# A change to a kernel

A Trainium2 kernel in raw Bass for eight cores. Each change is traced through the code before it is run; then its result is given, and at the end why.

## The inputs

From the reference program:

~~~python
D_MODEL = 1024
BATCH = 1
SEQ = 1024
DEPTH = 1
HG_HEADS = 4
HG_DK = 128
HG_DV = 128
HG_W = HG_HEADS * HG_DK
HG_VW = HG_HEADS * HG_DV
HG_CHUNK = 64
SB_HEADS = 8
SB_DH = 64
SB_W = SB_HEADS * SB_DH
DA_HEADS = 4
DA_DH = 64
DA_DV = 2 * DA_DH
DA_QK = DA_HEADS * 2 * DA_DH
DA_W = DA_HEADS * DA_DV
REL_BUCKETS = 32
REL_MAX_DIST = 128
D_FF = 2816
CONV_W = 3
Q_BLOCK = 128
N_BRANCH = 3
RMS_EPS = 1e-6
IN_SPLITS = (HG_W, HG_W, HG_VW, HG_VW,
             SB_W, SB_W, SB_W,
             DA_QK, DA_QK, DA_W,
             N_BRANCH * D_MODEL)
IN_WIDTH = sum(IN_SPLITS)
kernel_name = 'hybrid_hgrn2_stickbreak_diffattn_block'
_drawn_inputs = setup_inputs
def setup_inputs(seed: int = 0) -> dict:
    key = jax.random.key(seed)
    ks = jax.random.split(key, 18)
    def nrm(k, shape, scale):
        return jax.random.normal(k, shape, jnp.float32) * scale
    ff2 = 2 * D_FF
    return {
        'x': nrm(ks[0], (BATCH, SEQ, D_MODEL), 1.0),
        'attn_norm_w': 1.0 + nrm(ks[1], (DEPTH, D_MODEL), 0.05),
        'w_in': nrm(ks[2], (DEPTH, D_MODEL, IN_WIDTH), D_MODEL ** -0.5),
        'hgrn_lower_bounds': nrm(ks[3], (DEPTH, HG_W), 0.5),
        'hgrn_onorm_w': 1.0 + nrm(ks[4], (DEPTH, HG_DV), 0.05),
        'w_hgrn_out': nrm(ks[5], (DEPTH, HG_VW, D_MODEL), HG_VW ** -0.5),
        'w_sb_out': nrm(ks[6], (DEPTH, SB_W, D_MODEL), SB_W ** -0.5),
        'diff_lambda': nrm(ks[7], (DEPTH, 4, DA_DH), 0.1),
        'diff_onorm_w': 1.0 + nrm(ks[8], (DEPTH, DA_DV), 0.05),
        'w_diff_out': nrm(ks[9], (DEPTH, DA_W, D_MODEL), DA_W ** -0.5),
        'rel_bias': nrm(ks[10], (REL_BUCKETS, DA_HEADS), 0.5),
        'w_out': nrm(ks[11], (DEPTH, D_MODEL, D_MODEL), D_MODEL ** -0.5),
        'ffn_norm_w': 1.0 + nrm(ks[12], (DEPTH, D_MODEL), 0.05),
        'w_up': nrm(ks[13], (DEPTH, D_MODEL, ff2), D_MODEL ** -0.5),
        'conv_w': nrm(ks[14], (DEPTH, CONV_W, ff2), CONV_W ** -0.5),
        'conv_b': nrm(ks[15], (DEPTH, ff2), 0.01),
        'w_down': nrm(ks[16], (DEPTH, D_FF, D_MODEL), D_FF ** -0.5),
        'final_norm_w': 1.0 + nrm(ks[17], (D_MODEL,), 0.05),
    }
def setup_inputs(seed=0):
    import zlib
    import numpy as np
    out = dict(_drawn_inputs(seed))
    spreads = {}
    factors = {'hgrn_onorm_w': 3.697, 'conv_b': 8.0, 'diff_onorm_w': 3.813, 'ffn_norm_w': 3.15}
    for name, (base, spread) in spreads.items():
        noise = np.random.default_rng([zlib.crc32(name.encode()), seed]).standard_normal(out[name].shape)
        drawn = base * np.exp(spread * noise) if base else spread * noise
        out[name] = __import__('jax').numpy.asarray(drawn.astype(out[name].dtype))
    for name, factor in factors.items():
        out[name] = (out[name] * factor).astype(out[name].dtype)
    return out
~~~

## The kernel

This version passes the check below. Parts that the changes do not touch are left out, as marked.

~~~python
from contextlib import ExitStack
import math
import numpy as np
import concourse.bass as bass
from concourse import mybir
F32 = mybir.dt.float32
F32R = mybir.dt.float32r
I32 = mybir.dt.int32
ALU = mybir.AluOpType
ACT = mybir.ActivationFunctionType
AX = mybir.AxisListType
CORES = 8
P = 128
S = 1024
D = 1024
KT = D // P
HALF = 512
NT = S // P
HALO = 2
NQ = P + HALO
OWN = slice(HALO, NQ)
HEADS = 4
DH = 64
BT = 512 // P
LEVELS = 7
STEPS = LEVELS + 1
FT = 2816 // P
DOWN_LAG = 3
EPS = 1e-6
NEG = -1e30
CAUSAL = 3 * NEG
EXP_CAP = 40.0
QK_SCALE = DH ** -0.5
HG_SCALE = P ** -0.5
LAM_INIT = 0.8 - 0.6 * math.exp(0.0)
BUCKETS, MAX_DIST = 32, 128
EXP_LN = "natural_log_exp_and_others"
CHUNK = P
CHUNKS = S // CHUNK
X_SLOTS = 5
NORM_DVE = 4
SUMS_DVE = 3
PARTIAL = 2
ROWS_AT = 6
PAST = S - P
ASC = S + 1
DESC = 2 * P - 1
ROW = ASC + DESC
HG, SB, DA = range(3)
W_IN = {"hq": 0, "hf": 4, "hv": 8, "hg": 12, "sq": 16, "sk": 20, "sv": 24, "dq": 28, "dk": 32, "dv": 36, "gate": 40}
SLOTS, LATE_SLOTS = 4, 3
RAW_SLOTS, W_RAW, K_RAW, V_RAW, A_RAW = 9, 8, 8, 1, 4
BANKS = 4
IN_FLIGHT = 12
DMA_SCRATCH = 1024
def mlp_sequence():
    out = []
    for f in range(FT + DOWN_LAG):
        ups = [("up", (f, 0)), ("up", (f, 1))] if f < FT else []
        downs = [("down", (f - DOWN_LAG,))] if f >= DOWN_LAG else []
        out += downs + ups if f == FT - 1 else ups + downs
    return out
def make_units():
    units = [("in", W_IN["hv"] + i) for i in range(4)]
    units += [("in", W_IN[w] + i) for w in ("hq", "hg", "hf") for i in range(4)]
    units += [("in", W_IN["sv"] + i) for i in range(4)]
    units += [("in", W_IN[w] + i) for i in range(4) for w in ("sq", "sk")]
    units += [("in", W_IN[w] + i) for w in ("dv", "dk", "dq") for i in range(4)]
    units += [("in", W_IN["gate"] + i) for i in range(3 * KT)]
    units += [("branch", b, j) for b in range(3) for j in range(KT // 2)]
    units += [("out", d) for d in range(KT)]
    for kind, args in mlp_sequence():
        units.append(("up", args[0] + FT * args[1]) if kind == "up" else ("down", args[0]))
    return units
UNITS = make_units()
AT = {u: n for n, u in enumerate(UNITS)}
def make_groups():
    groups = []
    add = lambda kind, args, unit, parts=KT: groups.append((kind, args, AT[unit], parts))
    values = lambda b, w: [add("V", (b, g, i), ("in", W_IN[w] + 2 * g)) for g in range(2) for i in range(NT)]
    col = lambda w, u: ("in", W_IN[w] + u)
    for q in range(CHUNKS):
        for half in range(2):
            add("V", (HG, half, q), ("in", W_IN["hv"] + 2 * half))
    for w, kind in (("hq", "Q"), ("hg", "G")):
        for u in range(4):
            add(kind, (HG, u), col(w, u))
    for u in range(4):
        for h in range(2):
            add("F", (u, h), col("hf", u))
    values(SB, "sv")
    for u in range(4):
        if u == 0:
            add("Q", (SB, u), col("sq", u))
        add("K", (SB, u, 0), col("sk", u))
        if u:
            add("Q", (SB, u), col("sq", u))
        add("K", (SB, u, 1), col("sk", u))
    values(DA, "dv")
    for u in range(4):
        for h in range(2):
            add("K", (DA, u, h), col("dk", u))
    for u in range(4):
        add("Q", (DA, u), col("dq", u))
    for n in range(3 * KT):
        add("gate", (n,), col("gate", n))
    for b in range(3):
        for d in range(KT):
            add("y", (b, d), ("branch", b, d // 2), BT)
    for d in range(KT):
        add("out", (d,), ("out", d))
    for f in range(FT):
        for i in range(2):
            add("up", (f, i), ("up", f + FT * i))
    return groups
GROUPS = make_groups()
GROUP_AT = {(kind, args): g for g, (kind, args, _, _) in enumerate(GROUPS)}
def last_unit(g, part):
    kind, args, unit, parts = GROUPS[g]
    if kind == "V":
        return 2 if args[2] == NT - 1 and part == parts - 1 else 0
    if kind in ("F", "K"):
        return 1 if args[-1] == 1 and part == parts - 1 else 0
    if kind == "y":
        return 1 if args[1] % 2 == 1 and part == parts - 1 else 0
    return 1 if part == parts - 1 else 0
def used_events():
    at = {AT["down", f]: ("down_ps", f + 1) for f in range(FT)}
    for g, (_, _, unit, parts) in enumerate(GROUPS):
        for i in range(last_unit(g, parts - 1)):
            at[unit + i] = ("done", g + 1)
    return at
USED = used_events()
assert len(USED) == len(UNITS)
def is_split(n):
    kind, *args = UNITS[n]
    parts = ("hv", "hf", "sv", "sk", "dv", "dk")
    return kind == "down" or (kind == "in" and any(W_IN[w] <= args[0] < W_IN[w] + 4 for w in parts))
SPLITS = [n for n in range(len(UNITS)) if is_split(n)]
SPLIT_OF = {n: i for i, n in enumerate(SPLITS)}
LATE = SPLIT_OF[AT["down", 0]]
def before(i):
    size, first = (SLOTS, 0) if i < LATE else (LATE_SLOTS, LATE)
    return SPLITS[i - size] if i - size >= first else None
def hi_by(i):
    return "act" if i >= LATE or i == 2 else "pool"
def lo_by(i):
    return "dve" if i < SLOTS else "pool"
def count_to(by, engine, i):
    return sum(by(m) == engine for m in range(i + 1))
def is_plain(g):
    return GROUPS[g][0] == "V" and GROUPS[g][1][0] != SB
HI_GROUPS = [g for g, group in enumerate(GROUPS) if group[0] in "VK" and not is_plain(g)]
def make_order():
    order = []
    state = {"split": 0, "used": 0, "part": 0, "hi": 0}
    waiting = []
    def parts_of(*names, together=1):
        out = []
        for first in range(0, len(names), together):
            block = names[first:first + together]
            counts = [1 if name[0] == "down" else GROUPS[GROUP_AT[name]][3] for name in block]
            for part, name in [(part, name) for part in range(counts[0]) for name in block]:
                down, parts = name[0] == "down", counts[0]
                g = None if down else GROUP_AT[name]
                steps = [("down",) + name[1] if down else ("mm", g, part)]
                state["part"] += KT if down else 1
                state["used"] += 1 if down else last_unit(g, part)
                at = state["split"]
                if state["part"] - state["hi"] >= HI_GAP and at < len(SPLITS):
                    if state["used"] > (AT["branch", DA, KT // 2 - 1] if before(at) is None else before(at)):
                        steps.append(("hi", at))
                        waiting.append((state["part"] + (LO_LAG if at >= LATE else 0), at))
                        state["split"] += 1
                        state["hi"] = state["part"]
                while waiting and waiting[0][0] <= state["part"]:
                    steps.append(("lo", waiting.pop(0)[1]))
                if part == parts - 1 and not down:
                    steps.insert(1 if name[0] == "out" else len(steps), ("evac", g))
                out.append(steps)
        return out
    def run(parts, between=()):
        between = list(between)
        for n, steps in enumerate(parts):
            while between and between[0][0] <= n:
                order.append(between.pop(0)[1])
            order.extend(steps)
        order.extend(step for _, step in between)
    state["split"] = SLOTS
    order.extend([("sq", 0), ("add", 0), ("hi", 0), ("hi", 1), ("sum", 0), ("root", 0), ("lo", 0), ("lo", 1), ("norm", 0),
                  ("sq", 1), ("add", 1), ("hi", 2), ("lo", 2), ("hi", 3)])
    leaving = []
    for q in range(CHUNKS):
        halves = [parts_of(("V", (HG, half, q))) for half in range(2)]
        order.extend(leaving)
        leaving = [step for steps in halves[0] + halves[1] for step in steps if step[0] == "evac"]
        halves = [[[step for step in steps if step[0] != "evac"] for steps in parts] for parts in halves]
        if q == 0:
            run(halves[0], [(2, ("sum", 1))])
            order.extend([("root", 1), ("sq", 2), ("lo", 3), ("norm", 1), ("add", 2), ("sq", 3), ("add", 3), ("own",)])
            run(halves[1])
            continue
        if q + 3 < CHUNKS:
            order.extend([("sq", q + 3), ("add", q + 3)])
        first = [(1, ("sum", 2)), (2, ("root", 2)), (2, ("norm", 2)), (6, ("sum", 3))] if q == 1 else []
        run(halves[0], first or [(1, ("sum", q + 2))] * (q + 2 < CHUNKS) + [(4, ("rows",))] * (q == ROWS_AT))
        if q + 2 < CHUNKS:
            order.extend([("root", q + 2), ("norm", q + 2)])
        run(halves[1])
    order.extend(leaving)
    order.append(("wait_start",))
    run(parts_of(*[(kind, (HG, u)) for kind in "QG" for u in range(4)]))
    order.append(("hg_gate",))
    run(parts_of(("F", (0, 0)), ("F", (0, 1))))
    for u in range(1, HEADS):
        run(parts_of(("F", (u, 0)), ("F", (u, 1))),
            [(3, ("hg_state", u - 2)), (10, ("hg_halo", u - 2))] * (u >= 2) + [(11, ("hg_turn", u - 1))])
    levels = [(24, ("hg_diag",)), (30, ("hg_prep", 0)), (34, ("hg_diag_mm",)), (38, ("hg_prep", 1))]
    for l in range(LEVELS):
        levels.append((46 + 7 * l, ("hg_mm", l)))
        if l + 2 < LEVELS:
            levels.append((46 + 7 * l, ("hg_prep", l + 2)))
    levels += [(92, ("hg_inter",)), (99, ("hg_inter_mm",)), (102, ("hg_intra_mm",)),
               (102, ("fin", HG, 0)), (110, ("fin_mm", HG)), (110, ("fin", HG, 1))]
    run(parts_of(*[("V", (SB, g, i)) for g in range(2) for i in range(NT)]),
        [(3, ("hg_state", 2)), (17, ("hg_halo", 2)), (17, ("hg_turn", 3))] + levels[:1]
        + [(27, ("hg_state", 3))] + levels[1:3] + [(37, ("hg_halo", 3))] + levels[3:])
    order.append(("sb_setup",))
    run(parts_of(("Q", (SB, 0)), ("K", (SB, 0, 0)), ("K", (SB, 0, 1))))
    for u in range(1, 4):
        run(parts_of(("K", (SB, u, 0)), ("Q", (SB, u)), ("K", (SB, u, 1))),
            [(at, ("sb", NT * (u - 1) + j)) for j, at in enumerate((2, 5, 8, 10, 16, 18, 20, 22) if u == 1 else (2, 4, 6, 9, 15, 18, 20, 22))])
    run(parts_of(*[("V", (DA, 0, i)) for i in range(NT)]),
        [(7 + 4 * j, ("sb", NT * 3 + j)) for j in range(NT + SB_TAIL)])
    run(parts_of(*[("V", (DA, 1, i)) for i in range(NT)]))
    run(parts_of(*[("K", (DA, u, h)) for u in range(4) for h in range(2)]))
    order.append(("da_load",))
    run(parts_of(*[("Q", (DA, u)) for u in range(4)]))
    da = [(4, ("da_bias",)), (5, ("da_halo", 0)), (4, ("da_halo_exp",)), (9, ("da_logits", 0, 0)), (3, ("da_halo_norm",)),
          (6, ("da_logits", 0, 1)), (4, ("da_exp", 0)), (6, ("da_halo", 1)), (10, ("da_comb", 0)), (3, ("da_halo_put",)),
          (9, ("da_turn", 0))]
# ... lines 242 to 265 left out
HI_GAP = 3
DA_FIRST, DA_REST = 24, 24
LO_LAG = 8
TRI, REST, W_EXP, W_LO, PV = 2, 3, 3, 4, 5
SB_TAIL = PV
SIG_TILES = ((0, 2 * KT), (2 * KT, 3 * KT))
NZ, NE, NS, NW = 5, 2, 3, 3
C_SLOTS = 4
SILU_LAG, A_LAG, A_HI_LAG, A_LO_LAG = 1, 1, 2, 2
MASK_COLS = 5 * P + 4 * NQ
ORDER = make_order()
def make_places():
    step_at = {}
    for at, step in enumerate(ORDER):
        step_at[step] = at
    group_end = {}
    for g, (_, _, unit, parts) in enumerate(GROUPS):
        for i in range(last_unit(g, parts - 1)):
            group_end[unit + i] = step_at["mm", g, parts - 1]
    def released(n):
        return step_at["lo", SPLIT_OF[n]] if is_split(n) else group_end[n]
    slot = 0
    free = []
    for count, at in ((RAW_SLOTS, lambda i: 0),
                      (W_RAW, lambda i: group_end[SPLITS[LATE - SLOTS + i // 2]]),
                      (K_RAW, lambda i: step_at["da_logits", HEADS - 1, 1]),
                      (V_RAW, lambda i: step_at["da_pv", HEADS - 1]),
                      (A_RAW, lambda i: step_at["evac", GROUP_AT["y", (DA, KT - 1)]])):
# ... lines 294 to 296 left out
    places, issue, last = [], [], 0
    for n in range(len(UNITS)):
        at, slot = min(free)
        free.remove((at, slot))
        last = max(last, at, step_at["norm", 2] if n == SLOTS else 0)
# ... lines 302 to 305 left out
PLACES, ISSUED_AT = make_places()
def product(eng, out, a_hi, a_lo, b_hi, b_lo, start, stop):
    eng.matmul(out, a_hi, b_hi, start=start, stop=False, skip_group_check=True)
    eng.matmul(out, a_hi, b_lo, start=False, stop=False, skip_group_check=True)
    return eng.matmul(out, a_lo, b_hi, start=False, stop=stop, skip_group_check=True)
def f32(ap):
    return ap.bitcast(F32)
def at_least(eng, sem, value):
    if value > 0:
        eng.wait_ge(sem, value)
class Sems(dict):
    def __init__(self, nc, names):
        super().__init__((name, nc.alloc_semaphore(name)) for name in names.split())
SIGNALS = """
# ... lines 320 to 332 left out
def program(nc, dram, out):
    with ExitStack() as outer:
        sem = Sems(nc, SIGNALS)
        raw_in = [nc.alloc_semaphore(f"raw_in{i}") for i in range(IN_FLIGHT)]
        x_in = [nc.alloc_semaphore(f"x_in{i}") for i in range(X_SLOTS)]
        bias_rows = nc.dram_tensor("bias_rows", [HEADS, ROW], F32).ap()
        def sb(ctx, name, shape, dt=F32):
            return ctx.enter_context(nc.sbuf_tensor(name, shape, dt))
        stay = outer
        with ExitStack() as early:
            W = sb(early, "W", [P, SLOTS, 2, KT, P], F32R)
# ... lines 344 to 361 left out
        def filler(ctx, name, columns):
            sb(ctx, name, [P, columns])
        region_a, region_b = ExitStack(), ExitStack()
        hT = sb(region_a, "hT", [P, KT, 2, S], F32R)
        with ExitStack() as plain:
            v_plain = sb(plain, "v_plain", [P, NT, 2, 4 * P])
# ... lines 368 to 446 left out
        ps = [outer.enter_context(nc.psum_tensor(f"ps{i}", [P, 2 * HALF], F32)) for i in range(4)]
        bank = lambda b: ps[b // 2][:, (b % 2) * HALF:(b % 2 + 1) * HALF]
# ... lines 449 to 452 left out
        g_of = lambda kind, *args: GROUP_AT[kind, args]
        past_k = g_of("K", DA, 3, 1) + 1
        lead = lambda ap: ap.rearrange("p h q -> p (h q)")
        halves = lambda ap, l: ap.rearrange("p (b two t) -> p b two t", two=2, t=P >> (l + 1))
# ... lines 457 to 459 left out
        def ring(i, part):
            return W[:, i % SLOTS, part] if i < LATE else W_late[:, (i - LATE) % LATE_SLOTS, part]
        def raw_of(n):
            slot = PLACES[n]
            for tiles, count in ((raw, RAW_SLOTS), (raw_w, W_RAW), (raw_k, K_RAW), (raw_v, V_RAW), (raw_a, A_RAW)):
                if slot < count:
                    return tiles[:, slot]
                slot -= count
        def raw_loaded(eng, n):
            eng.wait_ge(raw_in[n % IN_FLIGHT], 16 * (n // IN_FLIGHT + 1))
        def split_wait(eng, i):
            engine = lo_by(i)
            eng.wait_ge(s[f"lo_{engine}"], count_to(lo_by, engine, i))
        def out_wait(eng, g):
            count = sum(is_plain(n) == is_plain(g) for n in range(g + 1))
            eng.wait_ge(s["values_out" if is_plain(g) else "evacuated"], count)
        def used_wait(eng, n):
            signal, count = USED[n]
            eng.wait_ge(s[signal], count)
        def make_hi(eng, i):
            raw_loaded(eng, SPLITS[i])
            if i >= LATE and before(i) is None:
                eng.wait_ge(s["m_sum"], 2 * KT)
            if before(i) is not None:
                used_wait(eng, before(i))
        def hi_wait(eng, i):
            engine = hi_by(i)
            eng.wait_ge(s[f"hi_{engine}"], count_to(hi_by, engine, i))
        def fin_tiles(b):
            if b == HG:
                return hg_o, tmp[:, 0:HEADS], by_head(logf[:, 0:HEADS * NQ])
            return da_o[:], by_head(lg[:, 0, 0:HEADS * NQ]), by_head(lg[:, 1, 0:HEADS * NQ])
        @block.sync
        def _(sp):
            def load_x(q):
                if q >= X_SLOTS:
                    sp.wait_ge(s["hT_lo_dve"], q - X_SLOTS + 1)
                    sp.wait_ge(s["hT_lo_pool"], q - X_SLOTS + 1)
                    sp.wait_ge(s["own_ok"], 1 if q == X_SLOTS else 3)
                sp.dma_start(xr[q % X_SLOTS][:], dram["x"][q]).then_inc(x_in[q % X_SLOTS], 16)
# ... lines 500 to 518 left out
            def load_bias(u):
                if u >= 2:
                    sp.wait_ge(s["lg_ok"], 1 + 4 * (u - 1))
                src = bias_rows[u, 2:2 + PAST]
                src = bass.AP(src.tensor, src.offset, [[1, P], [1, PAST]])
                sp.dma_start(bias[:, u % 2, P:S], src).then_inc(s[f"head_in{u % 2}"], 16)
# ... lines 525 to 584 left out
        def _(pool):
            pool.memset(ones[:], 1.0).then_inc(s["ones_ok"], 1)
            def copy(out_ap, in_ap):
                return pool.tensor_scalar(out_ap, in_ap, 1.0, 0.0, ALU.mult, ALU.add)
            def split_hi(n):
                if hi_by(n) == "pool":
                    make_hi(pool, n)
                    copy(ring(n, 0), raw_of(SPLITS[n])).then_inc(s["hi_pool"], 1)
            def split_lo(n):
                if lo_by(n) == "pool":
                    hi_wait(pool, n)
                    pool.tensor_tensor(ring(n, 1), raw_of(SPLITS[n]), f32(ring(n, 0)),
                                       ALU.subtract).then_inc(s["lo_pool"], 1)
            def head_bias(u):
                pool.wait_ge(s["head_in%d" % (u % 2)], 16 * (u // 2 + 1))
                pool.tensor_tensor(bias[:, u % 2, P:S], bias[:, u % 2, P:S], pad[:, P:S], ALU.add)
                copy(bias[:, u % 2, 0:P], own_bias[:, u]).then_inc(s["pad_ok"], 1)
            for step in ORDER:
# ... lines 603 to 628 left out
                elif kind == "hg_gate":
                    pool.wait_ge(s["rows_out"], 16)
                    pool.wait_ge(s["hT_lo_dve"], CHUNKS)
                    pool.wait_ge(s["hT_lo_pool"], CHUNKS)
                    pool.memset(suffix[:, 0:P], 0.0)
                    pool.memset(suffix[:, P:P + 1], NEG)
                    pool.memset(suffix[:, P + 1:P + 2], 0.0).then_inc(s["zeroed"], 1)
                    out_wait(pool, g_of("V", HG, 1, 0))
                    copy(v_own[:], v_plain[:, 0, 0]).then_inc(s["zeroed"], 1)
                elif kind == "hg_diag":
                    pool.wait_ge(s["arg_ok"], HEADS)
                    pool.memset(suffix[:, 0:HALF], 0.0).then_inc(s["zeroed"], 1)
                elif kind == "sb_setup":
                    pool.wait_ge(s["fin_o"], 1)
# ... lines 643 to 646 left out
                elif kind == "sb":
                    k = args[0]
                    i = k - W_EXP
                    if 0 <= i < HEADS * NT:
                        pool.wait_ge(s["w_ok"], i + 1)
                        at_least(pool, s["pv_ok"], i - NW + 1)
                        copy(w_hl[:, i % NW, 0], zc[:, i % NZ]).then_inc(s["w_hi"], 1)
                    if k < HEADS * NT:
                        pool.wait_ge(s["sp_ok"], k + 1)
# ... lines 656 to 679 left out
        def _(act):
            act.preload_act_table_set(EXP_LN)
            def split_hi(n):
                if hi_by(n) == "act":
                    make_hi(act, n)
                    act.activation(ring(n, 0), raw_of(SPLITS[n]), ACT.Copy).then_inc(s["hi_act"], 1)
            def evacuate(g):
                kind, args = GROUPS[g][:2]
                ps_g = bank(g % BANKS)
                if kind == "V":
                    b, half, i = args
                    act.wait_ge(s["done"], g + 1)
                    if b == SB and i == 0:
                        act.wait_ge(s["state_ps"], 2 * half + 2)
                    if b == DA and i == 0:
                        act.wait_ge(s["pv_ok"], 2 * NT * (half + 1))
                    cols = slice(2 * P * half, 2 * P * (half + 1))
                    if b == SB and i == 0 and half == 0:
                        act.wait_ge(s["zeroed"], 2)
                    if b == SB:
                        act.activation(v[:, i, 0, cols], ps_g[:, 0:2 * P], ACT.Copy).then_inc(s["v_hi"], 1)
                    else:
                        act.activation(v_plain[:, i, 0, cols], ps_g[:, 0:2 * P], ACT.Copy).then_inc(s["values_out"], 1)
                elif kind == "K":
                    b, u, h = args
                    act.wait_ge(s["done"], g + 1)
                    if b == SB:
                        act.wait_ge(s["fin_o"], 1)
                        at_least(act, s["z_ok"], NT * (u - 1))
                    else:
                        act.wait_ge(s["pv_ok"], HEADS * NT)
                    cols = slice(HALF * h, HALF * (h + 1))
                    slot = k01[:, u % 2] if b == SB else keys(u)
                    act.activation(slot[:, 0, cols], ps_g, ACT.Copy).then_inc(s["v_hi"], 1)
                elif kind == "F":
                    u, h = args
# ... lines 716 to 718 left out
                    at_least(act, s["turned"], u)
                    act.activation(hge[:, cols], ps_g, ACT.Abs).then_inc(s["abs_ok"], 1)
                    act.wait_ge(s["abs_ok"], n + 1)
                    act.activation(hge[:, cols], hge[:, cols], ACT.Exp, scale=-1.0).then_inc(s["exp_ok"], 1)
                    act.wait_ge(s["exp_ok"], n + 1)
                    act.activation(hge[:, cols], hge[:, cols], ACT.Ln, bias=1.0).then_inc(s["lnf_ok"], 1)
                    if h == 1:
                        out_wait(act, g)
                        act.activation(f128[:, u:u + 1], logf[:, P:P + 1], ACT.Exp).then_inc(s["tiny_ok"], 1)
                        act.activation(k128[:, u:u + 1], hge[:, P:P + 1], ACT.Exp, scale=-1.0).then_inc(s["tiny_ok"], 1)
# ... lines 729 to 796 left out
            def stick(k):
                K = HEADS * NT
# ... lines 799 to 818 left out
            for step in ORDER:
# ... lines 820 to 913 left out
                elif kind == "norm3":
                    act.preload_act_table_set(EXP_LN)
                    for half in range(2):
                        cols = slice(HALF * half, HALF * (half + 1))
                        act.wait_ge(s["down_ps"], FT + half)
                        act.activation(flat(h2[:])[:, cols], T1[:, cols], ACT.Square,
                                       accum_out=ss3[:, half:half + 1]).then_inc(s["sq3_ok"], 1)
                        if half == 0:
                            act.wait_ge(s["sq3_ok"], 1)
# ... lines 923 to 932 left out
        def _(dve):
            def split_lo(n):
                if lo_by(n) == "dve":
                    hi_wait(dve, n)
                    dve.tensor_tensor(ring(n, 1), raw_of(SPLITS[n]), f32(ring(n, 0)),
                                      ALU.subtract).then_inc(s["lo_dve"], 1)
            def evacuate(g):
                kind, args = GROUPS[g][:2]
                ps_g = bank(g % BANKS)
                if is_plain(g):
                    return
                if kind == "V" or kind == "K":
                    dve.wait_ge(s["v_hi"], HI_GROUPS.index(g) + 1)
                    if kind == "V":
                        b, half, i = args
                        cols = slice(2 * P * half, 2 * P * (half + 1))
                        dst, src, ps_g = v[:, i, 1, cols], v[:, i, 0, cols], ps_g[:, 0:2 * P]
                    else:
                        b, u, h = args
                        cols = slice(HALF * h, HALF * (h + 1))
                        slot = k01[:, u % 2] if b == SB else keys(u)
                        dst, src = slot[:, 1, cols], slot[:, 0, cols]
                    dve.tensor_tensor(dst, ps_g, f32(src), ALU.subtract).then_inc(s["evacuated"], 1)
                elif kind == "F":
                    log_gates(g, *args)
                elif kind == "up":
                    up(2 * args[0] + args[1])
                else:
# ... lines 961 to 963 left out
                    elif kind == "G":
                        dve.tensor_copy(sg[:, args[1]], ps_g[:, 0:NQ]).then_inc(s["evacuated"], 1)
                    elif kind == "gate":
                        dve.tensor_copy(sig[:, args[0]], ps_g[:, 0:NQ]).then_inc(s["evacuated"], 1)
                    elif kind == "y":
                        merge(g, *args)
                    else:
                        d = args[0]
                        if d == 0:
                            dve.wait_ge(s["x_own_in"], 32)
                            dve.wait_ge(s["m_sum"], 2 * KT)
                        dve.tensor_tensor(x2[:, d], ps_g[:, 0:NQ], x_own[:, d], ALU.add).then_inc(s["evacuated"], 1)
            def queries(g, b, u):
                ps_g = bank(g % BANKS)
                if b == HG:
                    dve.tensor_scalar(q4[:, u], ps_g[:, OWN], HG_SCALE, None, ALU.mult)
                    dve.tensor_scalar(q_halo[:, u], ps_g[:, 0:HALO], HG_SCALE, None, ALU.mult).then_inc(s["evacuated"], 1)
                elif b == SB:
                    dve.wait_ge(s["q_hi"], 2 * u + 2)
# ... lines 983 to 1027 left out
                dve.tensor_tensor(target, banks, sig[:, 2 * p:2 * p + 2], ALU.mult).then_inc(s["evacuated"], 2)
# ... lines 1029 to 1031 left out
            def tile_pair(p):
                return (tmp[:, 0:2], tmp[:, 2:4], y_pair[:])[p % 3]
            def add_pair(p):
                b, d = divmod(2 * p, KT)
                if p >= KT // 2:
                    out_wait(dve, g_of("y", b, d) + 1)
                    at_least(dve, s["m_sum"], 2 * p - 2 * KT + 2)
                    dve.tensor_tensor(m[:, d:d + 2], m[:, d:d + 2], tile_pair(p), ALU.add).then_inc(s["m_sum"], 2)
# ... lines 1040 to 1060 left out
            def keep(n):
                dve.wait_ge(s["step_ps"], n + 1)
                if n == 0:
                    dve.wait_ge(s["zeroed"], 3)
                    dve.wait_ge(s["levels_in"], 16)
                at_least(dve, s["keep_ok"], n)
                mask = LEVELS if n == 0 else n - 1
                dve.copy_predicated(score, levels[:, mask:mask + 1].to_broadcast([P, HEADS, P]),
                                    by_head(bank(4 + n % 2))).then_inc(s["keep_ok"], 1)
# ... lines 1070 to 1100 left out
            def stick(k):
                K = HEADS * NT
# ... lines 1103 to 1119 left out
            def negate_max(u):
                dve.wait_ge(s["lg_ok"], 1 + 4 * u + 4)
                dve.tensor_tensor(mx, half_mx[:, 0], half_mx[:, 1], ALU.max).then_inc(s["mx_ok"], 1)
                dve.wait_ge(s["mx_ok"], u + 1)
                dve.tensor_scalar(nm, mx, -1.0, None, ALU.mult).then_inc(s["nm_ok"], 1)
            def difference(u):
                n = 5 + 3 * u
                dve.wait_ge(s["p_ok"], 1 + 2 * u + 2)
                dve.reciprocal(rs, sm).then_inc(s["comb_ok"], 1)
                dve.wait_ge(s["comb_ok"], n)
                dve.tensor_tensor(rl, rs[:, 1:2], neg_lam, ALU.mult).then_inc(s["comb_ok"], 1)
                dve.tensor_scalar(lg[:, 0], lg[:, 0], rs[:, 0:1], None, ALU.mult).then_inc(s["comb_ok"], 1)
                dve.wait_ge(s["comb_ok"], n + 2)
                dve.scalar_tensor_tensor(out=lg[:, 0], in0=lg[:, 1], scalar=rl, in1=lg[:, 0], op0=ALU.mult,
                                         op1=ALU.add).then_inc(s["w_ready"], 1)
            for step in ORDER:
# ... lines 1136 to 1253 left out
                elif kind == "norm3":
                    dve.wait_ge(s["final_in"], 16)
                    for half in range(2):
                        cols = slice(HALF * half, HALF * (half + 1))
                        dve.wait_ge(s["sq3_ok"], half + 1)
                        dve.tensor_tensor(y3[:, cols], T1[:, cols], final_w[:, cols], ALU.mult).then_inc(s["yw3_ok"], 1)
                    dve.wait_ge(s["r3_ok"], 1)
# ... lines 1261 to 1263 left out
        def _(pe):
            def own_product(g, n, kt, moving, first, last):
                return pe.matmul(bank(g % BANKS)[:, 0:NQ], raw_of(n)[:, kt], moving, start=first, stop=last, skip_group_check=True)
            def part_of(g, part):
                kind, args, n, parts = GROUPS[g]
                first, last = part == 0, part == parts - 1
                ps_g = bank(g % BANKS)
                if first:
                    if g >= BANKS:
                        out_wait(pe, g - BANKS)
                    if is_split(n):
                        split_wait_all(SPLIT_OF[n] + (kind == "V"))
                    else:
                        raw_loaded(pe, n)
                if kind == "V":
                    b, half, i = args
                    if b == HG and half == 0 and first:
                        pe.wait_ge(s["hT_lo_dve"], i + 1)
                        pe.wait_ge(s["hT_lo_pool"], i + 1)
                    rows = slice(P * i, P * (i + 1))
                    slot = SPLIT_OF[n] % SLOTS
                    w_hi, w_lo = (W[:, slot:slot + 2, w, part] for w in range(2))
                    mm = product(pe, ps_g[:, 0:2 * P], hT[:, part, 0, rows], hT[:, part, 1, rows], w_hi, w_lo, first, last)
                elif kind in "FK":
                    cols = slice(HALF * args[-1], HALF * (args[-1] + 1))
                    mm = product(pe, ps_g, ring(SPLIT_OF[n], 0)[:, part], ring(SPLIT_OF[n], 1)[:, part], hT[:, part, 0, cols],
                                 hT[:, part, 1, cols], first, last)
                elif kind in ("Q", "G", "gate"):
                    if first:
                        pe.wait_ge(s["own_ok"], 3)
                    mm = own_product(g, n, part, h_own[:, part], first, last)
                elif kind == "y":
                    b, d = args
                    if first and d == 0:
                        if b == SB:
                            pe.wait_ge(s["so_hi"], 2 * HEADS)
                        else:
                            pe.wait_ge(s["fin_o"], 1 if b == HG else 2)
                    kt = BT * (d % 2) + part
                    mm = own_product(g, n, kt, oT[b][:, part], first, last)
# ... lines 1304 to 1313 left out
            def down(f):
                n, last = AT["down", f], f == FT - 1
                n = SPLIT_OF[n]
                split_wait_all(n)
                pe.wait_ge(s["a_lo"], f + 1)
                for half in range(2):
                    cols = slice(HALF * half, HALF * (half + 1))
                    w_hi, w_lo = (flat(ring(n, part))[:, cols] for part in range(2))
                    mm = product(pe, T1[:, cols], a_hl[:, f, 0], a_hl[:, f, 1], w_hi, w_lo, False, last)
                    if half == 1 or last:
                        mm.then_inc(s["down_ps"], 1)
            def split_wait_all(n):
                for k in ({n, n - 1} if n else {n}):
                    split_wait(pe, k)
            def stick(k):
                K = HEADS * NT
                if k < K:
                    u, j = divmod(k, NT)
                    if j == 0:
                        out_wait(pe, g_of("Q", SB, u))
                        pe.wait_ge(s["mask_ok"], 1)
                        out_wait(pe, g_of("K", SB, u, 1))
                    at_least(pe, s["zc_ok"], k - 1)
                    if k < 2:
# ... lines 1338 to 1362 left out
                i = k - PV
                if i >= 0:
                    u, j = divmod(i, NT)
                    pe.wait_ge(s["w_lo"], i + 1)
                    if j == 0:
                        at_least(pe, s["so_hi"], 2 * u)
                        out_wait(pe, g_of("V", SB, u // 2, NT - 1))
                    cols = slice(P * u, P * (u + 1))
                    mm = product(pe, bank(7)[:, 0:2 * NQ], v[:, j, 0, cols], v[:, j, 1, cols], w_hl[:, i % NW, 0],
                                 w_hl[:, i % NW, 1], j == 0, j == NT - 1)
                    mm.then_inc(s["pv_ok"], 1)
            for step in ORDER:
                kind, args = step[0], step[1:]
# ... lines 1376 to 1387 left out
                elif kind == "rows":
                    pe.wait_ge(s["rows_in"], 64)
                    pe.wait_ge(s["ln_ok"], CHUNKS)
                    for i in range(3):
                        cols = slice(HALF * i, min(ROW, HALF * (i + 1)))
                        pe.matmul(bank(5 + i)[0:HEADS, 0:cols.stop - cols.start], hot[:, ROW:ROW + HEADS], hot[:, cols],
                                  start=True, stop=True).then_inc(s["row_ps"], 1)
                elif kind == "hg_turn":
                    u = args[0]
                    if u == 0:
                        pe.wait_ge(s["row_ok"], 3)
                        pe.wait_ge(s["ln_ok"], CHUNKS)
                    pe.wait_ge(s["tiny_ok"], 2 * u + 2)
                    at_least(pe, s["krow_ok"], u)
# ... lines 1402 to 1406 left out
                        mm = pe.transpose(T0[:, P * (i - 1):P * i], hge[:, P * i:P * (i + 1)], ident[:])
                    mm.then_inc(s["turned"], 1)
                elif kind == "hg_state":
                    u = args[0]
                    cols = slice(P * u, P * (u + 1))
                    if u == 0:
                        out_wait(pe, g_of("V", HG, 1, NT - 1))
                    pe.wait_ge(s["xT_ok"], u + 1)
                    at_least(pe, s["s128_ok"], u)
                    for i in range(1, NT):
                        pe.matmul(bank(6)[:, 0:P], xT[:, i - 1], v_plain[:, i, 0, cols], start=i == 1, stop=i == NT - 1,
                                  skip_group_check=True)
                    pe.wait_ge(s["krow_ok"], u + 1)
                    pe.matmul(bank(6)[:, P:2 * P], krow[:], v_plain[0:1, 1, 0, cols], start=True, stop=True,
                              skip_group_check=True).then_inc(s["state_ps"], 1)
                elif kind == "hg_halo":
                    u = args[0]
                    pe.wait_ge(s["s128_ok"], u + 1)
                    if u == 0:
                        out_wait(pe, g_of("Q", HG, HEADS - 1))
                    at = 2 * P + 2 * u
                    pe.matmul(bank(7)[:, at:at + 1], S129[:], q_halo[:, u, 0:1], start=True, stop=True, skip_group_check=True)
# ... lines 1429 to 1507 left out
                elif kind == "da_pv":
                    u = args[0]
                    cols = slice(P * u, P * (u + 1))
                    pe.wait_ge(s["wT_act"], u + 1)
                    pe.wait_ge(s["wT_dve"], u + 1)
                    pe.wait_ge(s["halo_put"], u + 1)
                    if u == 0:
                        out_wait(pe, g_of("V", DA, 1, NT - 1))
                    for j in range(NT):
                        mm = pe.matmul(bank(6)[:, 0:NQ], v_plain[:, j, 0, cols], wT[:, j], start=j == 0, stop=j == NT - 1,
                                       skip_group_check=True)
                    mm.then_inc(s["da_pv"], 1)
                elif kind == "norm2":
                    pe.wait_ge(s["fin_ln"], 4)
# ... lines 1522 to 1539 left out
    sb = np.concatenate([eye, own, 1 - own, past, 1 - past, neg.reshape(P, -1)], axis=1).astype(np.float32)
# ... lines 1541 to 1558 left out
def col_tiles(w):
    r, c = w.shape
    return w.reshape(r // P, P, c // P, P).transpose(2, 1, 0, 3)
def kernel(**inputs):
# ... lines 1563 to 1565 left out
    tiles = {"in": col_tiles(a["w_in"][0]), "out": col_tiles(a["w_out"][0]), "up": col_tiles(a["w_up"][0])}
# ... lines 1567 to 1584 left out
    for core in range(CORES):
        first = P * core
        earlier = x[:first][::-1]
        rows = np.concatenate([x[first:first + P], earlier, np.zeros((PAST - first, D), x.dtype)])
# ... lines 1589 to 1595 left out
    dram = {n: nc.dram_tensor("in_" + n, v.shape, mybir.dt.from_np(v.dtype), kind="ExternalInput").ap()
            for n, v in maps[0].items()}
    out = nc.dram_tensor("out0", (P, D), F32, kind="ExternalOutput").ap()
# ... lines 1599 to 1603 left out
~~~

## The check

Each version is built for the chip and then run in the instruction-level simulator with its race detector on. The run must end, and the outputs must be finite and agree with the reference within bounds. A version can fail by a data race, a semaphore race, a deadlock, NaN or inf, wrong values, a read of memory that it has not written, or a refusal by the build. The simulator fills memory that was never written with NaN and refuses most reads of bytes that still belong to an earlier tile.

## Change 1, to the kernel above

~~~diff
--- before.py
+++ after.py
@@ -47,6 +47,7 @@
 DESC = 2 * P - 1
 ROW = ASC + DESC
 HG, SB, DA = range(3)
+LEFT, RIGHT, BOTH = range(3)
 W_IN = {"hq": 0, "hf": 4, "hv": 8, "hg": 12, "sq": 16, "sk": 20, "sv": 24, "dq": 28, "dk": 32, "dv": 36, "gate": 40}
 SLOTS, LATE_SLOTS = 4, 3
 RAW_SLOTS, W_RAW, K_RAW, V_RAW, A_RAW = 9, 8, 8, 1, 4
@@ -74,14 +75,22 @@
     return units
 UNITS = make_units()
 AT = {u: n for n, u in enumerate(UNITS)}
+def value_order(b):
+    if b == HG:
+        return [(half, i) for i in range(NT) for half in ((LEFT, RIGHT) if i == 0 else (BOTH,))]
+    if b == DA:
+        return [(half, i) for half in (LEFT, RIGHT) for i in range(NT)]
+    return [(LEFT, i) for i in range(2)] + [(BOTH, i) for i in range(2, NT)] + [(RIGHT, i) for i in range(2)]
+def value_cols(half):
+    return slice(0, 4 * P) if half == BOTH else slice(2 * P * half, 2 * P * (half + 1))
 def make_groups():
     groups = []
     add = lambda kind, args, unit, parts=KT: groups.append((kind, args, AT[unit], parts))
-    values = lambda b, w: [add("V", (b, g, i), ("in", W_IN[w] + 2 * g)) for g in range(2) for i in range(NT)]
+    values = lambda b, w: [add("V", (b, half, i), ("in", W_IN[w] + 2 * (half == RIGHT))) for half, i in value_order(b)]
     col = lambda w, u: ("in", W_IN[w] + u)
     for q in range(CHUNKS):
-        for half in range(2):
-            add("V", (HG, half, q), ("in", W_IN["hv"] + 2 * half))
+        for half in [half for half, i in value_order(HG) if i == q]:
+            add("V", (HG, half, q), ("in", W_IN["hv"] + 2 * (half == RIGHT)))
     for w, kind in (("hq", "Q"), ("hg", "G")):
         for u in range(4):
             add(kind, (HG, u), col(w, u))
@@ -118,7 +127,10 @@
 def last_unit(g, part):
     kind, args, unit, parts = GROUPS[g]
     if kind == "V":
-        return 2 if args[2] == NT - 1 and part == parts - 1 else 0
+        b, half, i = args
+        ends = {(HG, BOTH, NT - 1): 4, (SB, BOTH, NT - 1): 2, (SB, RIGHT, 1): 2, (DA, LEFT, NT - 1): 2,
+                (DA, RIGHT, NT - 1): 2}
+        return ends.get(args, 0) if part == parts - 1 else 0
     if kind in ("F", "K"):
         return 1 if args[-1] == 1 and part == parts - 1 else 0
     if kind == "y":
@@ -186,14 +198,25 @@
                 order.append(between.pop(0)[1])
             order.extend(steps)
         order.extend(step for _, step in between)
+    def run_chunk(blocks, first=(), middle=(), second=()):
+        if len(blocks) == 2:
+            run(blocks[0], first)
+            order.extend(middle)
+            run(blocks[1], second)
+        else:
+            run(blocks[0], [(at // 2, step) for at, step in first] + [(KT // 2, step) for step in middle]
+                + [(KT // 2 + at // 2, step) for at, step in second])
+    def wide(steps):
+        return [(at if at <= 16 else 16 + (at - 16) // 2 if at <= 112 else at - 48, step) for at, step in steps]
+    values = lambda b: parts_of(*[("V", (b, half, i)) for half, i in value_order(b)])
     state["split"] = SLOTS
     order.extend([("sq", 0), ("add", 0), ("hi", 0), ("hi", 1), ("sum", 0), ("root", 0), ("lo", 0), ("lo", 1), ("norm", 0),
                   ("sq", 1), ("add", 1), ("hi", 2), ("lo", 2), ("hi", 3)])
     leaving = []
     for q in range(CHUNKS):
-        halves = [parts_of(("V", (HG, half, q))) for half in range(2)]
+        halves = [parts_of(("V", (HG, half, q))) for half, i in value_order(HG) if i == q]
         order.extend(leaving)
-        leaving = [step for steps in halves[0] + halves[1] for step in steps if step[0] == "evac"]
+        leaving = [step for parts in halves for steps in parts for step in steps if step[0] == "evac"]
         halves = [[[step for step in steps if step[0] != "evac"] for steps in parts] for parts in halves]
         if q == 0:
             run(halves[0], [(2, ("sum", 1))])
@@ -203,10 +226,8 @@
         if q + 3 < CHUNKS:
             order.extend([("sq", q + 3), ("add", q + 3)])
         first = [(1, ("sum", 2)), (2, ("root", 2)), (2, ("norm", 2)), (6, ("sum", 3))] if q == 1 else []
-        run(halves[0], first or [(1, ("sum", q + 2))] * (q + 2 < CHUNKS) + [(4, ("rows",))] * (q == ROWS_AT))
-        if q + 2 < CHUNKS:
-            order.extend([("root", q + 2), ("norm", q + 2)])
-        run(halves[1])
+        run_chunk(halves, first or [(1, ("sum", q + 2))] * (q + 2 < CHUNKS) + [(4, ("rows",))] * (q == ROWS_AT),
+                  [("root", q + 2), ("norm", q + 2)] if q + 2 < CHUNKS else ())
     order.extend(leaving)
     order.append(("wait_start",))
     run(parts_of(*[(kind, (HG, u)) for kind in "QG" for u in range(4)]))
@@ -222,17 +243,15 @@
             levels.append((46 + 7 * l, ("hg_prep", l + 2)))
     levels += [(92, ("hg_inter",)), (99, ("hg_inter_mm",)), (102, ("hg_intra_mm",)),
                (102, ("fin", HG, 0)), (110, ("fin_mm", HG)), (110, ("fin", HG, 1))]
-    run(parts_of(*[("V", (SB, g, i)) for g in range(2) for i in range(NT)]),
+    run(values(SB), wide(
         [(3, ("hg_state", 2)), (17, ("hg_halo", 2)), (17, ("hg_turn", 3))] + levels[:1]
-        + [(27, ("hg_state", 3))] + levels[1:3] + [(37, ("hg_halo", 3))] + levels[3:])
+        + [(27, ("hg_state", 3))] + levels[1:3] + [(37, ("hg_halo", 3))] + levels[3:]))
     order.append(("sb_setup",))
     run(parts_of(("Q", (SB, 0)), ("K", (SB, 0, 0)), ("K", (SB, 0, 1))))
     for u in range(1, 4):
         run(parts_of(("K", (SB, u, 0)), ("Q", (SB, u)), ("K", (SB, u, 1))),
             [(at, ("sb", NT * (u - 1) + j)) for j, at in enumerate((2, 5, 8, 10, 16, 18, 20, 22) if u == 1 else (2, 4, 6, 9, 15, 18, 20, 22))])
-    run(parts_of(*[("V", (DA, 0, i)) for i in range(NT)]),
-        [(7 + 4 * j, ("sb", NT * 3 + j)) for j in range(NT + SB_TAIL)])
-    run(parts_of(*[("V", (DA, 1, i)) for i in range(NT)]))
+    run(values(DA), [(7 + 4 * j, ("sb", NT * 3 + j)) for j in range(NT + SB_TAIL)])
     run(parts_of(*[("K", (DA, u, h)) for u in range(4) for h in range(2)]))
     order.append(("da_load",))
     run(parts_of(*[("Q", (DA, u)) for u in range(4)]))
@@ -633,7 +652,7 @@
                     pool.memset(suffix[:, 0:P], 0.0)
                     pool.memset(suffix[:, P:P + 1], NEG)
                     pool.memset(suffix[:, P + 1:P + 2], 0.0).then_inc(s["zeroed"], 1)
-                    out_wait(pool, g_of("V", HG, 1, 0))
+                    out_wait(pool, g_of("V", HG, RIGHT, 0))
                     copy(v_own[:], v_plain[:, 0, 0]).then_inc(s["zeroed"], 1)
                 elif kind == "hg_diag":
                     pool.wait_ge(s["arg_ok"], HEADS)
@@ -689,17 +708,18 @@
                 if kind == "V":
                     b, half, i = args
                     act.wait_ge(s["done"], g + 1)
-                    if b == SB and i == 0:
-                        act.wait_ge(s["state_ps"], 2 * half + 2)
+                    if b == SB and (half, i) in ((LEFT, 0), (BOTH, 2)):
+                        act.wait_ge(s["state_ps"], 2 if half == LEFT else HEADS)
                     if b == DA and i == 0:
-                        act.wait_ge(s["pv_ok"], 2 * NT * (half + 1))
-                    cols = slice(2 * P * half, 2 * P * (half + 1))
-                    if b == SB and i == 0 and half == 0:
+                        act.wait_ge(s["pv_ok"], 2 * NT if half == LEFT else HEADS * NT)
+                    cols = value_cols(half)
+                    ps_g = ps_g[:, 0:cols.stop - cols.start]
+                    if b == SB and i == 0 and half == LEFT:
                         act.wait_ge(s["zeroed"], 2)
                     if b == SB:
-                        act.activation(v[:, i, 0, cols], ps_g[:, 0:2 * P], ACT.Copy).then_inc(s["v_hi"], 1)
+                        act.activation(v[:, i, 0, cols], ps_g, ACT.Copy).then_inc(s["v_hi"], 1)
                     else:
-                        act.activation(v_plain[:, i, 0, cols], ps_g[:, 0:2 * P], ACT.Copy).then_inc(s["values_out"], 1)
+                        act.activation(v_plain[:, i, 0, cols], ps_g, ACT.Copy).then_inc(s["values_out"], 1)
                 elif kind == "K":
                     b, u, h = args
                     act.wait_ge(s["done"], g + 1)
@@ -945,8 +965,8 @@
                     dve.wait_ge(s["v_hi"], HI_GROUPS.index(g) + 1)
                     if kind == "V":
                         b, half, i = args
-                        cols = slice(2 * P * half, 2 * P * (half + 1))
-                        dst, src, ps_g = v[:, i, 1, cols], v[:, i, 0, cols], ps_g[:, 0:2 * P]
+                        cols = value_cols(half)
+                        dst, src, ps_g = v[:, i, 1, cols], v[:, i, 0, cols], ps_g[:, 0:cols.stop - cols.start]
                     else:
                         b, u, h = args
                         cols = slice(HALF * h, HALF * (h + 1))
@@ -1272,18 +1292,19 @@
                     if g >= BANKS:
                         out_wait(pe, g - BANKS)
                     if is_split(n):
-                        split_wait_all(SPLIT_OF[n] + (kind == "V"))
+                        split_wait_all(SPLIT_OF[n] + (0 if kind != "V" else 3 if args[1] == BOTH else 1))
                     else:
                         raw_loaded(pe, n)
                 if kind == "V":
                     b, half, i = args
-                    if b == HG and half == 0 and first:
+                    if b == HG and half != RIGHT and first:
                         pe.wait_ge(s["hT_lo_dve"], i + 1)
                         pe.wait_ge(s["hT_lo_pool"], i + 1)
                     rows = slice(P * i, P * (i + 1))
                     slot = SPLIT_OF[n] % SLOTS
-                    w_hi, w_lo = (W[:, slot:slot + 2, w, part] for w in range(2))
-                    mm = product(pe, ps_g[:, 0:2 * P], hT[:, part, 0, rows], hT[:, part, 1, rows], w_hi, w_lo, first, last)
+                    tiles = 4 if half == BOTH else 2
+                    w_hi, w_lo = (W[:, slot:slot + tiles, w, part] for w in range(2))
+                    mm = product(pe, ps_g[:, 0:tiles * P], hT[:, part, 0, rows], hT[:, part, 1, rows], w_hi, w_lo, first, last)
                 elif kind in "FK":
                     cols = slice(HALF * args[-1], HALF * (args[-1] + 1))
                     mm = product(pe, ps_g, ring(SPLIT_OF[n], 0)[:, part], ring(SPLIT_OF[n], 1)[:, part], hT[:, part, 0, cols],
@@ -1366,7 +1387,7 @@
                     pe.wait_ge(s["w_lo"], i + 1)
                     if j == 0:
                         at_least(pe, s["so_hi"], 2 * u)
-                        out_wait(pe, g_of("V", SB, u // 2, NT - 1))
+                        out_wait(pe, g_of("V", SB, *((BOTH, NT - 1) if u < 2 else (RIGHT, 1))))
                     cols = slice(P * u, P * (u + 1))
                     mm = product(pe, bank(7)[:, 0:2 * NQ], v[:, j, 0, cols], v[:, j, 1, cols], w_hl[:, i % NW, 0],
                                  w_hl[:, i % NW, 1], j == 0, j == NT - 1)
@@ -1410,7 +1431,7 @@
                     u = args[0]
                     cols = slice(P * u, P * (u + 1))
                     if u == 0:
-                        out_wait(pe, g_of("V", HG, 1, NT - 1))
+                        out_wait(pe, g_of("V", HG, BOTH, NT - 1))
                     pe.wait_ge(s["xT_ok"], u + 1)
                     at_least(pe, s["s128_ok"], u)
                     for i in range(1, NT):
@@ -1512,7 +1533,7 @@
                     pe.wait_ge(s["wT_dve"], u + 1)
                     pe.wait_ge(s["halo_put"], u + 1)
                     if u == 0:
-                        out_wait(pe, g_of("V", DA, 1, NT - 1))
+                        out_wait(pe, g_of("V", DA, RIGHT, NT - 1))
                     for j in range(NT):
                         mm = pe.matmul(bank(6)[:, 0:NQ], v_plain[:, j, 0, cols], wT[:, j], start=j == 0, stop=j == NT - 1,
                                        skip_group_check=True)
~~~

### Trace

1. Hunks in order.
- Constants `LEFT, RIGHT, BOTH`.
- `value_order`, `value_cols`, `make_groups`: the V groups of HG and SB become wide groups over all 512 columns; group numbers change, and with them `bank(g % BANKS)`.
- `last_unit`: where units count as used.
- `run_chunk`, `wide`, the HG loop, SB and DA runs: positions of side steps in ORDER.
- Pool: `g_of("V", HG, RIGHT, 0)`.
- ACT and DVE evacuation: widths, `state_ps`, `pv_ok` waits, columns of `v`, `v_plain`.
- PE `part_of`: split wait, `hT` wait, up to four slots of `W`, full bank.
- PE waits in `stick`, `hg_state`, `da_pv` under new names.

2. Groups by hand. HG: `(LEFT,0),(RIGHT,0),(BOTH,1)..(BOTH,7)`, 9 groups where 16 stood. SB: 2 + 6 + 2 = 10 where 16 stood. DA: 16 in the same order as before. Each cell of chunk and half is covered once: HG chunk 0 by two halves and 1 to 7 wide; SB chunks 0 and 1 by LEFT and RIGHT, 2 to 7 wide. Coverage is complete.

3. Are unit releases still right? HG `(BOTH,7)` starts at unit hv+0 and releases 4 units. SB `(BOTH,7)` releases sv+0 and sv+1; `(RIGHT,1)` has unit sv+2 and releases sv+2, sv+3. No later group reads a released slot, and `len(USED) == len(UNITS)` still holds, since each V branch releases four.

4. Is the wide operand legal? `W[:, slot:slot + 4, w, part]` needs slot 0. SPLITS number hv 0..3, hf 4..7, sv 8..11, sk 12..15, dv 16..19. A wide group starts at split 0 or 8, both 0 modulo 4. The output is `ps_g[:, 0:512]`, 512 fp32 in one 2 KiB bank, which the Trainium skill's PSUM page allows for one matmul. The operands fit.

5. Does the wide group wait for all four splits? `split_wait_all(SPLIT_OF[n] + 3)` waits for 3 and 2, or 11 and 10. Counts by one engine climb in order: `lo_by` is dve for 0..3 (target 4) and pool for 8..11, so the last target implies the earlier ones. Split 11 needs `before(11)` = split 7, the last hf, used at the end of F(3,1). `make_order` can issue its hi there, and in any event within the HI_GAP spacing; the wide group first needs it at SB part 16. Adequate.

6. HG side steps. For q=1, `first` at 1, 2, 2, 6 becomes 0, 1, 1, 3, and `root 3`, `norm 3` land at 4: sum before root. For q=2, `sum 4` at 0, root and norm at 4. For q=6, `rows` at 2. The last chunk has none. `hT_lo_*` for chunk i is waited for by `half != RIGHT`, and `norm q+2` stands a chunk ahead. Order of cause and effect survives.

7. SB side steps through `wide`: 3, 17→16, 17→16, 24→20, 27→21, 30→23, 34→25, 37→26, 38→27, 46→31, 53→34, up to 88→52, 92→54, 99→57, 102→59, 110→63. The positions never fall and all lie below 80 parts. `("hg_state", 3)` at 21 precedes the evacuation of `(BOTH,2)` after part 23, which waits `state_ps` 4. `hg_turn 3` at 16 precedes state 3. No cycle appears in the printed waits.

8. Can `v` overwrite `v_plain` too early? LEFT 0 waits `state_ps` 2 and `zeroed` 2, as before; LEFT 1 follows on ACT. The first access to columns 256..511 is `(BOTH,2)`, which waits for all four states. `(RIGHT,0)` comes later still, and `v_own` was copied under `zeroed` 2. Guarded.

9. Consumers. `pv` for u<2 waits `(BOTH, 7)`, after both LEFT groups in `evacuated` order; for u≥2 it waits `(RIGHT, 1)`, the last. `hg_state` waits `(BOTH,7)` on `values_out`, count 9. `da_pv` waits DA RIGHT 7. DA `pv_ok` targets stay 16 and 32. The joined DA run puts the last `sb` at 7+4·12 = 55, inside the first 64 parts. These agree.

10. What else depends on group numbers? Banks 0..3 come from `g % BANKS`. Before the change the y groups began at 16+8+8 (HG) + 16+12 (SB) + 16+12 (DA) + 24 gates = 112, which is 0 modulo 4. Now: 9+16 = 25, +10+12 = 47, +28 = 75, +24 = 99. 99 modulo 4 is 3. The start moved by 13, an odd number.

11. Does a consumer need an even start? `merge` is partly left out, but its printed line is `dve.tensor_tensor(target, banks, sig[:, 2 * p:2 * p + 2], ALU.mult).then_inc(s["evacuated"], 2)`. One instruction multiplies two gate tiles 2p and 2p+1 and credits two evacuations, into a `tile_pair(p)`. So `banks` is one operand that has to hold the results of y groups 99+2p and 100+2p. The banks lie in separate tensors, `psum_tensor(f"ps{i}", [P, 2 * HALF], F32)`, two each: ps0 has banks 0 and 1, ps1 has 2 and 3.

12. First pair now: groups 99 and 100, written by `own_product` to `bank(g % BANKS)`, banks 3 and 0. Second pair: 101 and 102, banks 1 and 2. Third: 103 and 104, banks 3 and 0 again. No pair lies inside one `ps` tensor. In the passing code they were 0,1 and 2,3, always one tensor. The expression for `banks` is unseen, so each view of one tensor is tested: ps0 gives banks 0 and 1, ps1 gives banks 2 and 3. Either includes a bank that is not of this pair.

13. What happens to that extra bank? With ps0, bank 1 holds gate group 97 until PE starts group 101, whose only reuse wait is `out_wait(pe, g - BANKS)` for group 97, evacuated earlier. With ps1, bank 2 holds gate 98, and group 102 waits only for 98. Thus, once 99 and 100 are issued, PE goes on to 101 and 102 with no wait for DVE's merge of the first pair. DVE reads the extra bank while PE may write it; nothing printed orders them. Semaphores on `evacuated` protect groups under their true banks only: 103 waits for 99 and 104 for 100. The PSUM page warns that such a TensorE write against a VectorE read of one bank and quadrant is a `PSUM_COLLISION`.

14. Were the accesses ordered by luck, the product would still use a stale gate or a foreign y tile in place of one of the pair, giving finite wrong values. `up` also moved, from group 144 to 131, and `up(2 * args[0] + args[1])` receives no g; its bank expression is not printed, so nothing is concluded from it.

15. Weighing. The widened V path itself holds: waits, slots, coverage and order agree. The fault lies downstream, in the odd shift of 13 groups that breaks the pairing of banks in `merge`. An access across unordered engines is met during the run, before outputs are compared, so a race on a PSUM bank is ranked first, and wrong values second. The remaining doubt is the unseen definition of `banks`. The forecast is a data race between DVE's merge and PE's next y groups.

Verdict before the run: it fails with a data race (chance of passing: 8 in 100).

### Result

The version failed with a data race.

~~~text
PsumBankConflict: PSUM bank conflict (core 0): DVE READ(ps0) and the earlier PE WRITE(ps0) both use PSUM bank 1, partitions 0-31, and nothing orders them: the earlier instruction is PE instruction #2343 and engine DVE is only synchronized with PE instructions through #2339.
Prior Instruction I-6178 :  PE Matmult out=[dt.float32@ps0_set+512:[[1024, 128], [1, 130]]] in=[dt.float32@oT0_set+390:[[520, 128], [1, 130]], dt.float32@raw_w_set+3456:[[8192, 128], [1, 128]]] start_tensor_calc=False stop_tensor_calc=True tile_size=(128, 128) tile_position=(0, 0)  update:S[done]++1
Current Instruction I-2878 : DVE TensorTensor out=[dt.float32@m_set:[[1040, 128], [1, 260]]] in=[dt.float32@ps0_set:[[1024, 128], [512, 2], [1, 130]], dt.float32@sig_set:[[3120, 128], [1, 260]]] op=AluOpType.mult  update:S[evacuated]+=2
~~~

## Trying a fix

Steps 10 to 13: the DVE read of `ps0` is the merge of groups 99 and 100; PE #2343, bank 1, ends group 101, beyond #2339. A repair must restore `g % BANKS`; splitting HG chunk 1 makes the shift 12, aligning y, out and up at one place.

~~~diff
--- before.py
+++ after.py
@@ -78,5 +78,5 @@
 def value_order(b):
     if b == HG:
-        return [(half, i) for i in range(NT) for half in ((LEFT, RIGHT) if i == 0 else (BOTH,))]
+        return [(half, i) for i in range(NT) for half in ((LEFT, RIGHT) if i < 2 else (BOTH,))]
     if b == DA:
         return [(half, i) for half in (LEFT, RIGHT) for i in range(NT)]
~~~

HG now has 10 V groups, so y starts at 100, out at 124 and up at 132, all 0 modulo 4, and each merged pair shares one tensor. Chunk 1 takes the two-block branch of `run_chunk`, which restores its former order. The group releasing the four units stays `(BOTH, 7)`. HG Q, G, F and SB V groups still sit two banks off their old places. A fault in later code hidden by the first is the main risk. Chance of passing: 88 in 100.

The patched version passed the check.

The run confirms that a y start at 100, which is 0 modulo 4, cures the overlap; an even start that is 2 modulo 4 was not tried. No chip ran the patched version. The patch gives up one wide HG group, chunk 1. "A repair must restore `g % BANKS`" is too broad: the printed lines show only that a pair needs one `ps` tensor, and HG Q, G, F and SB V groups stay two banks off. `merge`, partly left out, is the other place to mend.

## Why change 1 failed

One operand over two adjacent banks of one `ps` tensor can hold a pair of y groups only if the pair starts at an even group number. The rule comes from `bank(g % BANKS)` and `merge`. Before the change 112 groups stood ahead of the first y, so every pair had a tensor to itself. A chip is harmed: the product takes the wrong bank's contents on any schedule, and a write by PE that meets the read in the same bank and quadrant is a `PSUM_COLLISION`.

The trace in hindsight. Step 10 decided it, and steps 11 to 13 drew the pairing and the unordered bank from it. Recounted: 25, 47, 75, 99; the `wide` positions; 131 for `up`; splits 0, 8 and their targets. One detail is false: step 11 puts the product into a `tile_pair(p)`, while the message shows the first pair written to `m_set` at offset 0; the printed `add_pair` adds a `tile_pair(p)` to `m` only from `p >= KT // 2` on. The forecast does not rest on that detail.

Steps 11 to 13 rested on the left-out definition of `banks` in `merge`, and said so. For the first pair the result settles that doubt: the view is `ps0`, the first of the two cases tested. Whether the view follows the group number or `p` stays open, since both could give `ps0` here. If it follows `p`, an even start is not enough, and the start has to be 0 modulo 4, as it is at 112 and at 100. Step 14's wrong values are the same fault and were not run to the outputs. Its open point on `up` stays unsettled; in the patched version `up` starts at 132, a multiple of 4.

To carry over. When a change alters how many groups share a running number that picks PSUM banks by modulo, recount the number at which every later consumer starts. Check any consumer that reads two groups as one operand over adjacent banks: here it needs at least an even start.
